# Start-up load order of the constant and per-layer vector tables, and wider weight tiles for the adaLN modulation matmuls on PE

A Trainium2 kernel in Tile, reviewed for correctness before it was run.

## The reference

~~~python
import jax, jax.numpy as jnp
from jax import lax
import numpy as np
D_MODEL = 2048
BATCH = 1
SEQ = 256
DEPTH = 2
HEAD_DIM = 64
RWKV_HEADS = 16
NSA_HEADS = 16
D_RWKV = RWKV_HEADS * HEAD_DIM
D_NSA = NSA_HEADS * HEAD_DIM
D_MIX = D_RWKV + D_NSA
DECAY_LORA = 96
AAA_LORA = 96
MV_LORA = 64
GATE_LORA = 256
GN_EPS = 64e-5
NSA_KV_HEADS = 4
NSA_KV = NSA_KV_HEADS * HEAD_DIM
CMP_BLOCK = 32
CMP_STRIDE = 16
CMP_HIDDEN = 256
SEL_BLOCK = 64
N_SELECT = 8
WINDOW = 512
Q_BLOCK = 128
ROPE_THETA = 10000.0
NEG = -1e30
FORCE = 1e4
D_FF = 4 * D_MODEL
LN_EPS = 1e-5
DN_ALPHA = (2 * DEPTH) ** 0.25
DN_BETA = (8 * DEPTH) ** -0.25
RWKV_COLS = 3 * D_RWKV + DECAY_LORA + AAA_LORA + GATE_LORA
NSA_COLS = D_NSA + 6 * NSA_KV + 3 * NSA_HEADS
IN_COLS = RWKV_COLS + NSA_COLS
kernel_name = "hymba_rwkv7_nsa_deepnorm_adaln"
def _layer_norm(x, g, b):
    xf = x.astype(jnp.float32)
    mu = xf.mean(-1, keepdims=True)
    var = jnp.mean(jnp.square(xf - mu), -1, keepdims=True)
    return ((xf - mu) * lax.rsqrt(var + LN_EPS) * g + b).astype(x.dtype)
def _rope(x, pos):
    half = HEAD_DIM // 2
    inv = ROPE_THETA ** (-jnp.arange(half, dtype=jnp.float32) / half)
    ang = pos.astype(jnp.float32)[:, None] * inv[None]
    cos = jnp.cos(ang)[None, :, None, :]
    sin = jnp.sin(ang)[None, :, None, :]
    x1, x2 = x[..., :half], x[..., half:]
    return jnp.concatenate([x1 * cos - x2 * sin, x2 * cos + x1 * sin], -1).astype(x.dtype)
def _token_shift(u):
    return jnp.pad(u, ((0, 0), (1, 0), (0, 0)))[:, :-1]
def _rwkv7_mix(u, v_first, mu, w0, w2, a0, a2, g2, k_k, k_a, r_k, lnx_g, lnx_b, v_res):
    B, T, _ = u.shape
    H, N = RWKV_HEADS, HEAD_DIM
    u = u + (_token_shift(u) - u) * mu
    r, k, v, xw, xa, xg = jnp.split(u, np.cumsum([D_RWKV] * 3 + [DECAY_LORA, AAA_LORA]).tolist(), axis=-1)
    w = -jax.nn.softplus(-(w0 + jnp.tanh(xw) @ w2)) - 0.5
    decay = jnp.exp(-jnp.exp(w.astype(jnp.float32)))
    a = jax.nn.sigmoid(a0 + xa @ a2)
    g = jax.nn.sigmoid(xg) @ g2
    if v_res is None:
        v_first = v
    else:
        v0, v1, v2 = v_res
        v = v + (v_first - v) * jax.nn.sigmoid(v0 + (v @ v1) @ v2)
    heads = lambda z: z.reshape(B, T, H, N).astype(jnp.float32)
    kk = heads(k * k_k)
    kk = kk / jnp.maximum(jnp.sqrt(jnp.sum(kk * kk, -1, keepdims=True)), 1e-12)
    k = k * (1 + (a - 1) * k_a)
    rh, kh, vh, ah, dh = heads(r), heads(k), heads(v), heads(a), heads(decay)
    def step(S, inp):
        r_t, w_t, k_t, v_t, kk_t, a_t = inp
        sa = jnp.einsum('bhvk,bhk->bhv', S, -kk_t)
        S = S * w_t[:, :, None, :] + sa[..., None] * (kk_t * a_t)[:, :, None, :] + v_t[..., None] * k_t[:, :, None, :]
        return S, jnp.einsum('bhvk,bhk->bhv', S, r_t)
    xs = tuple(jnp.moveaxis(z, 1, 0) for z in (rh, dh, kh, vh, kk, ah))
    _, o = lax.scan(step, jnp.zeros((B, H, N, N), jnp.float32), xs)
    o = jnp.moveaxis(o, 0, 1)
    mu_o = o.mean(-1, keepdims=True)
    var_o = jnp.mean(jnp.square(o - mu_o), -1, keepdims=True)
    o = ((o - mu_o) * lax.rsqrt(var_o + GN_EPS)).reshape(B, T, D_RWKV) * lnx_g + lnx_b
    bonus = jnp.sum(rh * kh * r_k, -1, keepdims=True) * vh
    o = (o + bonus.reshape(B, T, D_RWKV)) * g
    return o.astype(u.dtype), v_first
def _overlap_matrix(n_cmp, n_sel):
    pos = np.arange(n_cmp)[:, None] * CMP_STRIDE + np.arange(CMP_BLOCK)[None]
    m = ((pos // SEL_BLOCK)[..., None] == np.arange(n_sel)).sum(1) / CMP_BLOCK
    return jnp.asarray(m, jnp.float32)
def _compress(kv, pos_emb, w1, w2):
    B, T, G, N = kv.shape
    n_cmp = (T - CMP_BLOCK) // CMP_STRIDE + 1
    idx = np.arange(n_cmp)[:, None] * CMP_STRIDE + np.arange(CMP_BLOCK)[None]
    blocks = kv[:, idx] + pos_emb[:, None, :]
    blocks = jnp.transpose(blocks, (0, 3, 1, 2, 4)).reshape(B, G, n_cmp, CMP_BLOCK * N)
    return jax.nn.gelu(blocks @ w1) @ w2
def _nsa_mix(u, cmp_pos, cmp_w1, cmp_w2):
    B, T, _ = u.shape
    H, G, N = NSA_HEADS, NSA_KV_HEADS, HEAD_DIM
    HPG = H // G
    scale = N ** -0.5
    q, k_c, v_c, k_s, v_s, k_w, v_w, gate = jnp.split(u, np.cumsum([D_NSA] + [NSA_KV] * 6).tolist(), axis=-1)
    pos = jnp.arange(T)
    q = _rope(q.reshape(B, T, H, N), pos)
    k_c, k_s, k_w = (_rope(z.reshape(B, T, G, N), pos) for z in (k_c, k_s, k_w))
    v_c, v_s, v_w = (z.reshape(B, T, G, N) for z in (v_c, v_s, v_w))
    qg = q.reshape(B, T, G, HPG, N).transpose(0, 2, 3, 1, 4)
    kc = _compress(k_c, cmp_pos[0], cmp_w1[0], cmp_w2[0])
    vc = _compress(v_c, cmp_pos[1], cmp_w1[1], cmp_w2[1])
    n_cmp = kc.shape[2]
    cmask = (jnp.arange(n_cmp) * CMP_STRIDE + CMP_BLOCK - 1)[None, :] <= pos[:, None]
    s = jnp.einsum('bghtd,bgcd->bghtc', qg, kc).astype(jnp.float32) * scale
    p_cmp = jax.nn.softmax(jnp.where(cmask, s, NEG), -1) * cmask
    o_cmp = jnp.einsum('bghtc,bgcd->bghtd', p_cmp.astype(vc.dtype), vc)
    n_sel = T // SEL_BLOCK
    k_top = min(N_SELECT, n_sel)
    imp = jnp.einsum('bgtc,cs->bgts', p_cmp.sum(2), _overlap_matrix(n_cmp, n_sel))
    blk = jnp.arange(n_sel)[None]
    cur = (pos // SEL_BLOCK)[:, None]
    forced = (blk == 0) | (blk == cur) | (blk == cur - 1)
    causal = blk * SEL_BLOCK <= pos[:, None]
    imp = jnp.where(forced, FORCE, jnp.where(causal, imp, -1.0))
    _, sel_idx = lax.top_k(imp, k_top)
    ks_blocks = k_s.reshape(B, n_sel, SEL_BLOCK, G, N).transpose(0, 3, 1, 2, 4)
    vs_blocks = v_s.reshape(B, n_sel, SEL_BLOCK, G, N).transpose(0, 3, 1, 2, 4)
    kw_pad = jnp.pad(k_w, ((0, 0), (WINDOW, 0), (0, 0), (0, 0)))
    vw_pad = jnp.pad(v_w, ((0, 0), (WINDOW, 0), (0, 0), (0, 0)))
    n_q = T // Q_BLOCK
    q_blocks = qg.reshape(B, G, HPG, n_q, Q_BLOCK, N).transpose(3, 0, 1, 2, 4, 5)
    idx_blocks = sel_idx.reshape(B, G, n_q, Q_BLOCK, k_top).transpose(2, 0, 1, 3, 4)
    b_ix = jnp.arange(B)[:, None, None, None]
    g_ix = jnp.arange(G)[None, :, None, None]
    def block_attn(args):
        qi, qb, ib = args
        t = qi * Q_BLOCK + jnp.arange(Q_BLOCK)
        ksel = ks_blocks[b_ix, g_ix, ib]
        vsel = vs_blocks[b_ix, g_ix, ib]
        kpos = ib[..., None] * SEL_BLOCK + jnp.arange(SEL_BLOCK)
        smask = kpos <= t[:, None, None]
        ss = jnp.einsum('bghqd,bgqkld->bghqkl', qb, ksel).astype(jnp.float32) * scale
        ss = jnp.where(smask[:, :, None], ss, NEG).reshape(B, G, HPG, Q_BLOCK, -1)
        ps = jax.nn.softmax(ss, -1).reshape(B, G, HPG, Q_BLOCK, k_top, SEL_BLOCK)
        o_s = jnp.einsum('bghqkl,bgqkld->bghqd', ps.astype(vsel.dtype), vsel)
        start = qi * Q_BLOCK
        kw = lax.dynamic_slice_in_dim(kw_pad, start, Q_BLOCK + WINDOW, axis=1)
        vw = lax.dynamic_slice_in_dim(vw_pad, start, Q_BLOCK + WINDOW, axis=1)
        spos = start - WINDOW + jnp.arange(Q_BLOCK + WINDOW)
        wmask = (spos[None] <= t[:, None]) & (t[:, None] - spos[None] < WINDOW) & (spos[None] >= 0)
        sw = jnp.einsum('bghqd,bsgd->bghqs', qb, kw).astype(jnp.float32) * scale
        pw = jax.nn.softmax(jnp.where(wmask, sw, NEG), -1)
        o_w = jnp.einsum('bghqs,bsgd->bghqd', pw.astype(vw.dtype), vw)
        return o_s, o_w
    o_slc, o_win = lax.map(block_attn, (jnp.arange(n_q), q_blocks, idx_blocks))
    o_cmp = o_cmp.transpose(0, 3, 1, 2, 4).reshape(B, T, H, N)
    o_slc = o_slc.transpose(1, 0, 4, 2, 3, 5).reshape(B, T, H, N)
    o_win = o_win.transpose(1, 0, 4, 2, 3, 5).reshape(B, T, H, N)
    gate = jax.nn.sigmoid(gate).reshape(B, T, H, 3)
    o = gate[..., 0:1] * o_cmp + gate[..., 1:2] * o_slc + gate[..., 2:3] * o_win
    return o.reshape(B, T, D_NSA).astype(u.dtype)
def setup_inputs(seed: int = 0) -> dict:
    key = jax.random.key(seed)
    keys = iter(jax.random.split(key, 40))
    nrm = lambda shape, s: jax.random.normal(next(keys), shape, jnp.float32) * s
    unif = lambda shape, lo, hi: jax.random.uniform(next(keys), shape, jnp.float32, lo, hi)
    L, D = DEPTH, D_MODEL
    return {
        "x": nrm((BATCH, SEQ, D), 1.0),
        "c": nrm((BATCH, D), 1.0),
        "w_ada": nrm((L, D, 6 * D), 0.2 * D ** -0.5),
        "b_ada": nrm((L, 6 * D), 0.02),
        "w_in": nrm((L, D, IN_COLS), D ** -0.5),
        "rwkv_mu": unif((L, RWKV_COLS), 0.0, 1.0),
        "rwkv_w0": unif((L, D_RWKV), -6.5, -1.5),
        "rwkv_w2": nrm((L, DECAY_LORA, D_RWKV), 0.5 * DECAY_LORA ** -0.5),
        "rwkv_a0": nrm((L, D_RWKV), 0.1),
        "rwkv_a2": nrm((L, AAA_LORA, D_RWKV), 0.5 * AAA_LORA ** -0.5),
        "rwkv_g2": nrm((L, GATE_LORA, D_RWKV), GATE_LORA ** -0.5),
        "rwkv_k_k": 0.85 + nrm((L, D_RWKV), 0.05),
        "rwkv_k_a": 1.0 + nrm((L, D_RWKV), 0.05),
        "rwkv_r_k": nrm((L, RWKV_HEADS, HEAD_DIM), 0.1),
        "rwkv_lnx_g": 1.0 + nrm((L, D_RWKV), 0.05),
        "rwkv_lnx_b": nrm((L, D_RWKV), 0.02),
        "rwkv_v0": nrm((L - 1, D_RWKV), 0.1),
        "rwkv_v1": nrm((L - 1, D_RWKV, MV_LORA), D_RWKV ** -0.5),
        "rwkv_v2": nrm((L - 1, MV_LORA, D_RWKV), 0.5 * MV_LORA ** -0.5),
        "nsa_cmp_pos": nrm((L, 2, CMP_BLOCK, HEAD_DIM), 0.1),
        "nsa_cmp_w1": nrm((L, 2, CMP_BLOCK * HEAD_DIM, CMP_HIDDEN), (CMP_BLOCK * HEAD_DIM) ** -0.5),
        "nsa_cmp_w2": nrm((L, 2, CMP_HIDDEN, HEAD_DIM), CMP_HIDDEN ** -0.5),
        "w_out": nrm((L, D_MIX, D), DN_BETA * D_MIX ** -0.5),
        "ln1_g": 1.0 + nrm((L, D), 0.05),
        "ln1_b": nrm((L, D), 0.02),
        "mlp_w1": nrm((L, D, D_FF), D ** -0.5),
        "mlp_w2": nrm((L, D_FF, D), DN_BETA * D_FF ** -0.5),
        "ln2_g": 1.0 + nrm((L, D), 0.05),
        "ln2_b": nrm((L, D), 0.02),
    }
def reference(x, c, w_ada, b_ada, w_in, rwkv_mu, rwkv_w0, rwkv_w2, rwkv_a0, rwkv_a2, rwkv_g2,
              rwkv_k_k, rwkv_k_a, rwkv_r_k, rwkv_lnx_g, rwkv_lnx_b, rwkv_v0, rwkv_v1, rwkv_v2,
              nsa_cmp_pos, nsa_cmp_w1, nsa_cmp_w2, w_out, ln1_g, ln1_b, mlp_w1, mlp_w2, ln2_g, ln2_b):
    cond = jax.nn.silu(c)
    v_first = None
    for i in range(DEPTH):
        mod = cond @ w_ada[i] + b_ada[i]
        sh_m, sc_m, gt_m, sh_f, sc_f, gt_f = [m[:, None, :] for m in jnp.split(mod, 6, axis=-1)]
        h = x * (1 + sc_m) + sh_m
        u = h @ w_in[i]
        v_res = None if i == 0 else (rwkv_v0[i - 1], rwkv_v1[i - 1], rwkv_v2[i - 1])
        o_rwkv, v_first = _rwkv7_mix(u[..., :RWKV_COLS], v_first, rwkv_mu[i], rwkv_w0[i], rwkv_w2[i],
                                     rwkv_a0[i], rwkv_a2[i], rwkv_g2[i], rwkv_k_k[i], rwkv_k_a[i],
                                     rwkv_r_k[i], rwkv_lnx_g[i], rwkv_lnx_b[i], v_res)
        o_nsa = _nsa_mix(u[..., RWKV_COLS:], nsa_cmp_pos[i], nsa_cmp_w1[i], nsa_cmp_w2[i])
        y = jnp.concatenate([o_rwkv, o_nsa], axis=-1) @ w_out[i]
        x = _layer_norm(DN_ALPHA * x + (1 + gt_m) * y, ln1_g[i], ln1_b[i])
        h = x * (1 + sc_f) + sh_f
        y = jnp.square(jax.nn.relu(h @ mlp_w1[i])) @ mlp_w2[i]
        x = _layer_norm(DN_ALPHA * x + (1 + gt_f) * y, ln2_g[i], ln2_b[i])
    return x
_drawn_inputs = setup_inputs
def setup_inputs(seed=0):
    import zlib
    import numpy as np
    out = dict(_drawn_inputs(seed))
    spreads = {}
    factors = {'rwkv_w2': 8.0,
     'rwkv_a0': 6.341,
     'rwkv_k_k': 6.233,
     'rwkv_k_a': 5.112,
     'rwkv_lnx_g': 5.844,
     'rwkv_lnx_b': 8.0,
     'rwkv_v0': 8.0,
     'nsa_cmp_pos': 5.565}
    for name, (base, spread) in spreads.items():
        noise = np.random.default_rng([zlib.crc32(name.encode()), seed]).standard_normal(out[name].shape)
        drawn = base * np.exp(spread * noise) if base else spread * noise
        out[name] = __import__('jax').numpy.asarray(drawn.astype(out[name].dtype))
    for name, factor in factors.items():
        out[name] = (out[name] * factor).astype(out[name].dtype)
    return out
~~~

## The kernel before

This version passed the check below.

Parts that the change does not touch are left out, as marked.

~~~python
import math
from contextlib import ExitStack, nullcontext
import numpy as np
import concourse.bacc as bacc
import concourse.bass as bass
import concourse.tile as tile
from concourse import mybir
from concourse.bass_utils import run_bass_kernel_spmd
FT = mybir.dt.float32
FR = mybir.dt.float32r
I32 = mybir.dt.int32
AF = mybir.ActivationFunctionType
OP = mybir.AluOpType
PSUM = bass.MemoryType.PSUM
D, T, NL, FF = 2048, 256, 2, 8192
ALPHA = float((2 * NL) ** 0.25)
LN_EPS, GN_EPS = 1e-5, 64e-5
NEG = -1e30
NC_CMP = 15
NS = 20
G1 = 7
LAM = -0.5 * math.exp(-0.5)
KORD = [0, 1, 2, 3, 8, 9, 10, 11, 12, 13, 14, 15, 4, 5, 6, 7]
PAIRS = [(4 * (2 * (j // 4)) + j % 4, 4 * (2 * (j // 4) + 1) + j % 4) for j in range(8)]
# ... lines 25 to 29 left out
NV = _o
# ... lines 31 to 36 left out
NCST = _o
def constants():
# ... lines 39 to 57 left out
    put("cos", np.tile(np.cos(ang).T, (4, 1)))
    put("sin", np.tile(np.sin(ang).T, (4, 1)))
# ... lines 60 to 74 left out
def lay_out(a):
    f = np.float32
    a = {k: np.asarray(v) for k, v in a.items()}
    out = {"xT": np.ascontiguousarray(a["x"][0].T.reshape(16, 128, T).transpose(1, 0, 2)), "c": a["c"].reshape(1, D)}
    out["wada"] = np.ascontiguousarray(a["w_ada"].transpose(0, 2, 1)).reshape(NL, 96, 128, D)
    w = a["w_ada"][0]
    sel = np.array([i for g in range(8) for o in (0, D) for i in range(o + 256 * g, o + 256 * g + 256)])
    out["wad0"] = w[:, sel].reshape(8, 2, 128, 8, 512).transpose(3, 0, 2, 1, 4).reshape(64, 128, 1024)
    sel = np.array([i for g in range(12) for i in range(4096 + 512 * g, 4096 + 512 * g + 512)])
    out["wad1"] = w[:, sel].reshape(8, 2, 128, 12, 512).transpose(3, 0, 2, 1, 4).reshape(96, 128, 1024)
    out["cT"] = a["c"].reshape(16, 128).T
    RW, NB = 3520, 3520 + 1024
# ... lines 87 to 90 left out
    order += list(range(2048, 3072))
    rk = lambda p: list(range(p * 128, p * 128 + 128)) + list(range(1024 + p * 128, 1024 + p * 128 + 128))
    order += [i for p in range(4) for i in rk(p)]
    for i in (0, 1, 2, 4):
# ... lines 95 to 101 left out
    assert len(order) == 6144
    w = np.concatenate([a["w_in"], np.zeros((NL, D, 1), f)], 2)[:, :, order]
    def normal(w):
        l, k, n = w.shape
# ... lines 106 to 114 left out
    rows = list(range(1024)) + [1024 + h * 64 + d for j in range(8) for h in PAIRS[j] for d in range(64)]
    w = a["w_out"][:, np.array(rows)].reshape(NL, 16, 128, D)[:, KORD].reshape(NL, D, D)
    out["wout"] = np.concatenate([np.concatenate([normal(w[:1, :, :1024]), kout(w[1:, :, :1024], 1)], 0), normal(w[..., 1024:])], 1)
    w = a["mlp_w1"]
    out["w1"] = np.concatenate([kout(w[..., :1024], 1), normal(w[..., 1024:])], 1)
    w = a["mlp_w2"]
    out["w2"] = np.concatenate([normal(w[:, g * 2048:(g + 1) * 2048]) for g in range(4)], 1)
    ch = lambda v: v.reshape(NL, -1, 128).transpose(0, 2, 1)
    vec = np.zeros((NL, 128, NV), f)
    def put(n, v, l=slice(None)):
        o, wd = VOFF[n]
        vec[l, :, o:o + wd] = v
    put("bada", ch(a["b_ada"]))
    rcols = np.concatenate([order[:2560], order[3584:4608]])
    mu = np.concatenate([a["rwkv_mu"], np.zeros((NL, 6128 - 3520 + 1), f)], 1)[:, rcols]
    put("mu", ch(mu))
    for n, s in (("w0", "w0"), ("a0", "a0"), ("kk", "k_k"), ("ka", "k_a"), ("rk", "r_k"), ("lg", "lnx_g"), ("lb", "lnx_b")):
        put(n, ch(a["rwkv_" + s].reshape(NL, -1)))
    put("v0", a["rwkv_v0"].reshape(8, 128).T, 1)
    for n, s in (("l1g", "ln1_g"), ("l1b", "ln1_b"), ("l2g", "ln2_g"), ("l2b", "ln2_b")):
        put(n, ch(a[s]))
    out["vec"] = vec
    out["cst"] = constants()
    wa2 = np.stack([a["rwkv_w2"].reshape(NL, 96, 8, 128), a["rwkv_a2"].reshape(NL, 96, 8, 128)], 3)
    out["wa2"] = np.ascontiguousarray(wa2.transpose(0, 2, 1, 3, 4)).reshape(NL, 8, 96, 256)
    out["g2"] = np.ascontiguousarray(a["rwkv_g2"].reshape(NL, 2, 128, 8, 128).transpose(0, 3, 2, 1, 4)).reshape(NL, 8, 128, 256)
    out["v1"] = np.ascontiguousarray(a["rwkv_v1"].reshape(8, 128, 64).transpose(1, 0, 2)).reshape(128, 512)
    out["v2"] = np.ascontiguousarray(a["rwkv_v2"].reshape(64, 1024))
    out["cw1"] = np.ascontiguousarray(a["nsa_cmp_w1"].reshape(NL, 2, 4, 4, 128, 256).transpose(0, 1, 2, 4, 3, 5)).reshape(NL, 2, 4, 128, 1024)
    out["cw2"] = np.ascontiguousarray(a["nsa_cmp_w2"].reshape(NL, 2, 2, 128, 64).transpose(0, 3, 1, 2, 4)).reshape(NL, 128, 256)
    pos = a["nsa_cmp_pos"].reshape(NL, 2, 16, 2, 64).transpose(0, 4, 1, 3, 2).reshape(NL, 64, 64)
    out["pos"] = np.concatenate([pos, pos], 1)
    return {k: np.ascontiguousarray(v, dtype=f) for k, v in out.items()}
def tile_trunk(tc, ap, outT, dbg=None):
    nc = tc.nc
    V, A, G, PE, SY = nc.vector, nc.scalar, nc.gpsimd, nc.tensor, nc.sync
    with ExitStack() as ctx:
        sb = ctx.enter_context(tc.tile_pool(name="sb", bufs=1))
        psp = ctx.enter_context(tc.tile_pool(name="psp", bufs=1, space=PSUM))
        drp = ctx.enter_context(tc.tile_pool(name="drp", bufs=1, space=bass.MemoryType.DRAM))
        BUFS = {"S": 52, "OG": 4, "wf": 5, "wh": 4, "wl": 4, "UR": 8, "TM": 8, "BK": 8, "SV": 2, "QB": 5, "ZV": 2, "Us": 2, "rk": 4, "sh": 2,
                "loa": 1, "loc": 1, "sm": 1, "pc": 2, "tya": 6, "tyc": 6, "tyn": 8,}
        def st(tag, shape, dt=FT, name=None):
            if dbg is not None:
                dbg.setdefault("_sz", {})
                dbg["_sz"][tag] = max(dbg["_sz"].get(tag, 0), int(np.prod(shape[1:])) * 4 * BUFS.get(tag, 1))
            return sb.tile(shape, dt, name=name or tag, tag=tag, bufs=BUFS.get(tag, 1))
        def slab(dt=FT, name="slab"):
            return st("S", [128, T], dt, name)
        def mx(th, shape, name="mx"):
            return psp.tile(shape, FT, name=name, tag="mx" + th, bufs=1 if th in "mn" else 2)
        def accb(shape, name="acc", tag="acc"):
            return psp.tile(shape, FT, name=name, tag=tag, bufs=2)
        def tiny(th, n, dt=FT):
            return st("ty" + th, [128, n], dt)
        cst = st("cst", [128, NCST])
        SY.dma_start(cst, ap["cst"])
        cs = lambda n: cst[:, COFF[n][0]:COFF[n][0] + COFF[n][1]]
        ident = cs("ident")
        Dt = st("Dt", [128, 32, 32])
        G.memset(Dt, 0.0)
        ax_d = drp.tile([128, 16, T], FT, name="ax_d")
        v_d = [drp.tile([128, 8, T], FT, name=f"v_d{l}") for l in range(NL)]
        def mm(o, l, r, start=True, stop=True):
            return PE.matmul(o, l, r, start=start, stop=stop, skip_group_check=True)
        def dump(name, t):
            if dbg and name in dbg:
                SY.dma_start(dbg[name], t)
        def split(hi_src, lo_src=None):
            hi, lo = slab(FR, "hi"), slab(FR, "lo")
            A.copy(hi, hi_src)
            V.tensor_sub(lo, lo_src if lo_src is not None else hi_src, hi.bitcast(FT))
            return hi, lo
        def unit(src):
            wf = st("wf", [128, 1024])
            SY.dma_start(wf, src)
            out = []
            for i in range(2):
                wh, wl = st("wh", [128, 512], FR), st("wl", [128, 512], FR)
                s = slice(i * 512, i * 512 + 512)
                with tc.high_priority(1000000):
                    A.copy(wh, wf[:, s])
                    V.tensor_sub(wl, wf[:, s], wh.bitcast(FT))
                out.append((wh, wl))
            def part(o, n=128):
                s = slice(o % 512, o % 512 + n)
                return out[o // 512][0][:, s], out[o // 512][1][:, s]
            return part
        def mm3(o, w, x, first, last):
            (wh, wl), (xh, xl) = w, x
# ... lines 205 to 207 left out
        fill, done, count = [None], [0], [0]
        def block(src, u0, xs, evict, rot=False, prio=500000):
            bank = accb([128, 2, T])
            acc = bank[:, 0]
            for u in range(2):
                w = unit(src[u0 + u])
                for k in range(8):
                    mm3(acc, w(k * 128), xs[u * 8 + k], u + k == 0, u * 8 + k == 15)
# ... lines 216 to 218 left out
            with tc.high_priority(prio):
                evict(acc, bank[:, 1]) if rot else evict(acc)
        def kouter(src, u0, xs, evict):
            accs = [accb([128, 2, T], tag=t) for t in ("acc", "acc", "mxc", "mxc")]
            for kt in range(16):
                w = unit(src[u0 + kt])
                for b in range(8):
                    mm3(accs[b // 2][:, b % 2], w(b * 128), xs[kt], kt == 0 and b % 2 == 0, kt == 15)
            with tc.high_priority(500000):
                for b in range(8):
                    evict(b, accs[b // 2][:, b % 2])
        def start(src, hs, ahead, sums):
            lead = (x for g in range(1, 8) for x in ahead(g))
            n, steps, off = 0, 0, 1
            for g in range(8):
                for j, s in enumerate(sums):
                    if j % 2 == 0:
                        w = unit(src[g * len(sums) // 2 + j // 2])
                    bank = accb([128, 2, T], tag=("acc", "mxc", "mxa")[j % 3])
                    for k in range(2):
                        for i in range(2):
                            mm3(bank[:, i], w(j % 2 * 512 + k * 256 + i * 128), hs[2 * g + k], k + i == 0, k == 1)
                            n += 1
                            while steps < off + n // len(sums):
                                next(lead, None)
                                steps += 1
                    with tc.high_priority(500000):
                        if g == 0:
                            A.copy(s, bank)
                        else:
                            V.tensor_add(s, s, bank)
        def rsqrt(y, v, t):
            V.tensor_scalar(y.bitcast(I32), v.bitcast(I32), -0.5, 1597463007.0, op0=OP.mult, op1=OP.add)
            for _ in range(3):
                V.tensor_mul(t, y, y)
                V.scalar_tensor_tensor(t, t, -0.5, v, op0=OP.mult, op1=OP.mult)
                V.scalar_tensor_tensor(y, t, 1.5, y, op0=OP.add, op1=OP.mult)
        def head_rsqrt(th, sq, ind, floor):
            tp = mx(th, [128, 2, 2], "tp")
            for i in range(2):
                mm(tp[:, i], sq[:, i * 128:i * 128 + 128], ind)
            v, y, t = tiny(th, 4), tiny(th, 4), tiny(th, 4)
            V.tensor_scalar(v, tp.rearrange("p a b -> p (a b)"), floor, None, op0=OP.max)
            rsqrt(y, v, t)
            ex = st("ex" + th, [128, 4, 64])
            V.tensor_copy(ex, y[:, :, None].to_broadcast([128, 4, 64]))
            b = mx(th, [128, T], "rb")
            for i in range(2):
                PE.transpose(b[:, i * 128:i * 128 + 128], ex[:, 2 * i:2 * i + 2].rearrange("p a b -> p (a b)"), ident)
            return b
        vecs, mods, modh = [], [], st("modh", [128, 96])
        for l in range(NL):
            v = st(f"vec{l}", [128, NV])
            SY.dma_start(v, ap["vec"][l])
            vecs.append(v)
            mods.append((st(f"mod{l}", [128, 96]), modh))
        def vc(l, n, i=None, w=1):
            o, wd = VOFF[n]
            return vecs[l][:, o:o + wd] if i is None else vecs[l][:, o + i:o + i + w]
        def cond_half(h, after):
            cb, th = st("SV", [128, 1024], name="cond"), st("QB", [128, 1024], name="condt")
            src = ap["c"]
            SY.dma_start(cb, bass.AP(tensor=src.tensor, offset=src.offset + h * 1024, ap=[[0, 128], [1, 1024]]))
            A.activation(th, cb, AF.Tanh, scale=0.5)
            with tc.issue_after(after):
                V.scalar_tensor_tensor(cb, th, 1.0, cb, op0=OP.add, op1=OP.mult)
            return cb
        gate = [None]
        def ada_load(l, b, h):
            wa = st("QB", [128, 1024], name="wa")
            SY.dma_start(wa, ap["wada"][l, b, :, h * 1024:h * 1024 + 1024])
            return l, b, h, wa
        def ada_sum(l, b, h, wa, cb):
            mod, half = mods[l]
            init = vc(l, "bada", b) if h == 0 else half[:, b:b + 1]
            dst = (half if h == 0 else mod)[:, b:b + 1]
            with tc.issue_after(gate[0]) if gate[0] else nullcontext():
                V.tensor_tensor_reduce(wa, wa, cb, 0.5, init, OP.mult, OP.add, dst)
        MODG = {n: i * 16 for i, n in enumerate(("sh_m", "sc_m", "gt_m", "sh_f", "sc_f", "gt_f"))}
        def md(l, n, i=0, w=16):
            return mods[l][0][:, MODG[n] + i:MODG[n] + i + w]
        cT, cTt = st("cT", [128, 16]), tiny("n", 16)
        SY.dma_start(cT, ap["cT"])
        A.activation(cTt, cT, AF.Tanh, scale=0.5)
        V.scalar_tensor_tensor(cT, cTt, 1.0, cT, op0=OP.add, op1=OP.mult)
        V.tensor_scalar(cT, cT, 0.5, None, op0=OP.mult)
        one_sc = st("osc0", [128, 16])
        hs = []
        def ada_pe(src, u0, dst, bank, tag, n, gs):
            gv = bank([128, 512], "gv")
            for q in range(4):
                ws = []
                for u in range(4 * q // n, 4 * (q + 1) // n):
                    w = st(tag, [128, n, 512], name="wap")
                    part = src[u0 + u * n // 2].rearrange("p (a b) -> p a b", a=2)
                    SY.dma_start(w, part if n == 2 else part[:, u % 2:u % 2 + 1])
                    ws += [w[:, k] for k in range(n)]
                def part_mm(c):
                    kt = 4 * q + c
                    return mm(gv[c * 32:c * 32 + 32], cT[:, kt:kt + 1].to_broadcast([128, 32]), ws[c], q == 0, q == 3).ins
                with tc.issue_after(part_mm(3)), tc.high_priority(3000000):
                    for c in range(3):
                        part_mm(c)
                yield
            w = 512 // len(gs)
            for i, g in enumerate(gs):
                gs[i] = st(g, [128, w], name="gs")
                A.copy(gs[i], gv[:, i * w:i * w + w])
            gt = gv.rearrange("p (a b) -> p a b", a=4)
            for i in range(4):
                PE.transpose(gt[:, i], gs[i * 128 // w][:, i * 128 % w:i * 128 % w + 128], ident)
            V.tensor_reduce(dst, gt[:, :, 0:128:32], axis=mybir.AxisListType.X, op=OP.add)
        def first(g):
            m4 = tiny("n", 4)
            yield from ada_pe(ap["wad0"], 8 * g, m4, lambda *a: mx("nm"[g % 2], *a), "UR", 1, ["QN"])
            xs = []
            for kt in (2 * g, 2 * g + 1):
                xs.append(st("BK", [128, T], name="xin"))
                SY.dma_start(xs[-1], ap["xT"][:, kt])
            with tc.high_priority(2000000):
                operands(g, m4, xs)
        def operands(g, m4, xs):
            ks = slice(2 * g, 2 * g + 2)
            V.tensor_add(md(0, "sh_m")[:, ks], m4[:, 0:2], vc(0, "bada", MODG["sh_m"] + 2 * g, 2))
            V.tensor_add(md(0, "sc_m")[:, ks], m4[:, 2:4], vc(0, "bada", MODG["sc_m"] + 2 * g, 2))
            V.tensor_scalar(one_sc[:, ks], md(0, "sc_m")[:, ks], 1.0, None, op0=OP.add)
            for kt, x in zip((2 * g, 2 * g + 1), xs):
                hi, lo, h = slab(FR, "hhi"), slab(FR, "hlo"), st("sh", [128, T + 1], name="h")
                A.activation(hi, x, AF.Identity, bias=md(0, "sh_m", kt, 1), scale=one_sc[:, kt:kt + 1])
                V.tensor_scalar(h[:, :T], x, one_sc[:, kt:kt + 1], md(0, "sh_m", kt, 1), op0=OP.mult, op1=OP.add)
                V.tensor_sub(lo, h[:, :T], hi.bitcast(FT))
                hs.append((hi, lo))
        for l in range(NL):
            dv = st(f"dv", [128, 28 + 8 * 5], name="dv")
            omu, hw0, ha0, hka, omka, hv0 = dv[:, 0:28], dv[:, 28:36], dv[:, 36:44], dv[:, 44:52], dv[:, 52:60], dv[:, 60:68]
            V.tensor_scalar(omu, vc(l, "mu"), -1.0, 1.0, op0=OP.mult, op1=OP.add)
            for dst, n in ((hw0, "w0"), (ha0, "a0"), (hka, "ka"), (hv0, "v0")):
                V.tensor_scalar(dst, vc(l, n), 0.5, None, op0=OP.mult)
            V.tensor_scalar(omka, vc(l, "ka"), -0.5, 1.0, op0=OP.mult, op1=OP.add)
            win = ap["win"][l]
            def shifted(acc, b, dst):
                t = st("sh", [128, T + 1], name="sht")
                G.memset(t[:, 0:1], 0.0)
                A.mul(t[:, 1:T + 1], acc, vc(l, "mu", b))
                V.scalar_tensor_tensor(dst, acc, omu[:, b:b + 1], t[:, 0:T], op0=OP.mult, op1=OP.add)
            lora, vT, rkt = {}, [None] * 8, {}
            def ev0(b, acc):
                t = st(f"lx{b}", [128, T]) if b < 4 else slab(name="vT") if b < 12 else st("rk", [128, T])
# ... lines 367 to 383 left out
            else:
                kouter(win, 0, hs, ev0)
                for b in range(8, 12):
                    block(win, 16 + 2 * (b - 8), hs, lambda acc, b=b: ev0(b, acc))
            gp_ = mx("n", [128, 2, 64], "gp")
            for i in range(2):
# ... lines 390 to 398 left out
            if l > 0:
                v1 = st("QB", [128, 8, 64], name="v1")
                v2 = st("QB", [64, 1024], name="v2")
                SY.dma_start(v2, ap["v2"])
                SY.dma_start(v1, ap["v1"].rearrange("p (a b) -> p a b", a=8))
                pv = mx("n", [64, T], "pv1")
                for p in range(8):
# ... lines 406 to 408 left out
                for p in range(8):
                    vf = st("BK", [128, T], name="vf")
                    SY.dma_start(vf, v_d[0][:, p])
                    z = mx("nm"[p % 2], [128, T], "pv2")
                    mm(z, v2[:, p * 128:p * 128 + 128], pvs)
                    th = st("n2", [128, T])
# ... lines 415 to 419 left out
            for p in range(8):
                SY.dma_start(v_d[l][:, p], vT[p])
            mix = [None] * 16
            def rwkv_a(pi, p, r, k, H):
                vt = slab(name="vt")
                SY.dma_start(vt, v_d[l][:, pi])
                wa = st("loa", [96, 256], name="wa2")
                SY.dma_start(wa, ap["wa2"][l, pi])
                zw, za = mx("a", [128, T], "zw"), mx("a", [128, T], "za")
                mm(zw, wa[:, 0:128], lora[0][0:96])
# ... lines 430 to 449 left out
                bk = st("a9", [128, 4, 3, 64])
                c4 = lambda x: x.rearrange("p (c t) -> p c t", c=4)
                V.scalar_tensor_tensor(ta, ta, 1.0, kkn, op0=OP.add, op1=OP.mult)
                V.scalar_tensor_tensor(bk[:, :, 0], c4(ta), 0.5, c4(Pi), op0=OP.mult, op1=OP.mult)
# ... lines 454 to 458 left out
                for h, (me, ot) in enumerate(halves):
                    ur, tm = st("UR", [128, 4, 128]), st("TM", [128, 4, 128])
                    H["UR"][p][h], H["TM"][p][h] = ur, tm
                    G.memset(tm, 0.0)
                    V.tensor_mul(ur[me, :, 0:64], c4(kkn)[me], P[me, :, 0:64])
                    V.tensor_mul(ur[me, :, 64:128], c4(r)[me], P[me, :, 1:65])
                for c in range(4):
                    for h, (me, ot) in enumerate(halves):
                        mm(mts[h][:, c], bk[me, c, h:h + 2].rearrange("p a b -> p (a b)"), H["UR"][p][h][me, c])
                for h, (me, ot) in enumerate(halves):
                    ur, tm, mt = H["UR"][p][h], H["TM"][p][h], mts[h]
                    rm = cs("rmask")
                    V.tensor_mul(ur[ot], mt[ot], rm[ot, None, :].to_broadcast([64, 4, 128]))
# ... lines 472 to 494 left out
            def rwkv_b(H):
                Mu, Tt = st("QB", [128, 32, 32], name="Mu"), st("QB", [128, 32, 32], name="Tt")
                V.transpose(Mu.rearrange("p a b -> p (a b)"), Dt.rearrange("p a b -> p (a b)"))
                G.memset(Tt, 0.0)
                G.memset(Tt.rearrange("p a b -> p (a b)")[:, 0:1024:33], 1.0)
                tmp = st("Sc", [128, 256], name="fs")
                for j in range(31):
# ... lines 502 to 505 left out
                    V.tensor_sub(Tt[:, j + 1:32, 0:w], Tt[:, j + 1:32, 0:w], x)
                O1 = st("QB", [128, 32, 32], name="O1")
                V.transpose(O1.rearrange("p u t -> p t u"), Tt)
                for h in range(2):
                    for q in range(2):
                        r0 = h * 64 + q * 32
                        for p in range(4):
                            (A.copy if q == 0 else V.tensor_copy)(H["TM"][p][h][r0:r0 + 32, :, q * 32:q * 32 + 32],
                                                                 O1[r0:r0 + 32, p * 4:p * 4 + 4])
                O2 = st("QB", [128, 32, 32], name="O2")
                V.transpose(O2.rearrange("p u c -> p c u"), Tt.rearrange("p i c -> p c i"))
                for h in range(2):
                    q0, q1 = h * 64, h * 64 + 32
                    hp = mx("c", [128, 4, 4, 32], "hp")
                    for p in range(4):
                        for c in range(4):
                            mm(hp[q1:q1 + 32, p, c], H["TM"][p][h][q0:q0 + 32, c, 32:64], O2[q0:q0 + 32, p * 4 + c])
                    hsb = st("QB", [128, 4, 4, 32], name="hsb")
                    A.copy(hsb[q1:q1 + 32], hp[q1:q1 + 32])
                    xp = mx("c", [128, 4, 4, 32], "xp")
# ... lines 526 to 530 left out
            def rwkv_c(H):
                SV = H["SV"]
# ... lines 533 to 537 left out
                for c in range(4):
                    up = mx("c", [128, 4, 64], "up")
                    for p in range(4):
                        for h in range(2):
                            mm(up[h * 64:h * 64 + 64, p], H["UR"][p][h][:, c, 0:64], SV[h][:, p, c])
                    us = st("Us", [128, 4, 64])
                    A.copy(us, up)
# ... lines 545 to 548 left out
                    ZV = [st(f"ZV", [128, 4, 64]) for _ in range(2)]
# ... lines 550 to 569 left out
                    for p in range(4):
                        for h in range(2):
                            o = op[h * 64:h * 64 + 64, p]
                            mm(o, SV[h][:, p, c], H["UR"][p][h][:, c, 64:128], True, False)
                            mm(o, ZV[h][:, p], H["TM"][p][h][:, c, 64:128], False, True)
                    for p in range(4):
                        A.copy(og[p][:, c * 64:c * 64 + 64], op[:, p])
            def rwkv_out(H, half):
# ... lines 578 to 587 left out
                for p in range(4):
                    og, pi = H["og"][p], half * 4 + p
                    g2 = st("loc", [128, 256], name="g2")
                    SY.dma_start(g2, ap["g2"][l, pi])
                    ex = st("exc", [128, 2, 2, 64])
                    V.tensor_copy(ex, y.rearrange("p (a b) -> p a b", a=2)[:, :, 2 * p:2 * p + 2, None].to_broadcast([128, 2, 2, 64]))
                    rb = mx("c", [128, 2, T], "rb")
                    for i in range(2):
                        PE.transpose(rb[:, 0, i * 128:i * 128 + 128], ex[:, i].rearrange("p a b -> p (a b)"), ident)
                    mm(rb[:, 1], g2[:, 0:128], lora[2], True, False)
                    mm(rb[:, 1], g2[:, 128:256], lora[3], False, True)
                    V.tensor_mul(og, og, rb[:, 0])
                    V.tensor_scalar(og, og, vc(l, "lg", pi), vc(l, "lb", pi), op0=OP.mult, op1=OP.add)
                    V.tensor_add(og, og, H["bv"][p])
                    mix[pi] = H["bv"][p]
                    V.tensor_mul(mix[pi], og, rb[:, 1])
            def half_in(half):
                H = {"UR": [[None] * 2 for _ in range(4)], "TM": [[None] * 2 for _ in range(4)], "BK": [[None] * 2 for _ in range(4)],
                     "bv": [None] * 4, "SV": [st("SV", [128, 4, 4, 64], name="SV") for _ in range(2)],
                     "PC": st("PC", [128, 4, 4])}
                for p in range(4):
                    pi = half * 4 + p
                    for i in range(2):
                        b = 12 + 2 * pi + i
                        if l > 0 or b >= NS:
                            block(win, 2 * b if half == 0 else 2 * (b + 8), hs, lambda acc: ev0(b, acc))
                        elif b >= 16:
                            ev0(b, sums[b // 2][:, b % 2])
                    rwkv_a(pi, p, rkt.pop(2 * pi), rkt.pop(2 * pi + 1), H)
                return H
            def half_out(half, H):
                rwkv_b(H)
                rwkv_c(H)
                rwkv_out(H, half)
            def mid_ada(g):
                m4 = st("m4", [128, 4])
                if g < G1:
                    yield from ada_pe(ap["wad1"], 8 * g, m4, lambda *a: mx("m", *a), "wf", 2, ["S", "S"])
                else:
                    yield from ada_pe(ap["wad1"], 8 * g, m4, lambda *a: mx("c", *a), "UR", 1, ["QN"])
                o = 32 + 4 * g
                V.tensor_add(mods[0][0][:, o:o + 4], m4, vc(0, "bada", o, 4))
            ada_gen = (x for g in range(12 if l == 0 else 0) for x in mid_ada(g))
            def extra(n):
                for _ in range(n):
                    next(ada_gen, None)
                    done[0] += 1
            def spread(n):
                want[0] += 4 * G1 / (72 - 2 * NS)
                while done[0] < min(int(want[0]), 4 * G1):
                    extra(1)
            want = [0.0]
            fill[0] = spread if l == 0 else None
            half_out(0, half_in(0))
            def rope(acc, rp, dst):
                x = st("n1", [128, T], name="rx")
                A.copy(x, acc)
                mm(rp, cs("rot"), x, False, True)
                V.tensor_mul(x, x, cs("cos"))
                s = st("n2", [128, T], name="rsn")
                V.tensor_mul(s, rp, cs("sin"))
                V.tensor_add(dst, x, s)
            u = 40
            cin = [[None] * 2 for _ in range(2)]
            for kv in range(2):
                for gp in range(2):
                    t = slab(name="cin")
                    cin[kv][gp] = t
                    block(win, u, hs, lambda acc, rp, t=t: rope(acc, rp, t) if kv == 0 else A.copy(t, acc), True)
                    u += 2
            pos = st("pos", [128, 2, 2, 16])
            SY.dma_start(pos, ap["pos"][l].rearrange("p (a b c) -> p a b c", a=2, b=2))
            cw2 = st("cw2", [128, 2, 2, 64])
            SY.dma_start(cw2, ap["cw2"][l].rearrange("p (a b c) -> p a b c", a=2, b=2))
            kcd = st("kcd", [128, 2, 2, 16])
            G.memset(kcd, 0.0)
            vcb = st("vcb", [32, 2, 128])
            def compress_in(kv):
                kcp = st("QN", [128, 16, 4, 16], name="kcp")
                G.memset(kcp[:, :, :, NC_CMP:16], 0.0)
                for g in range(4):
                    rows = slice((g % 2) * 64, (g % 2) * 64 + 64)
                    for jj in range(2):
                        src = cin[kv][g // 2]
                        s = bass.AP(tensor=src.tensor, offset=src[rows, jj:jj + 1].offset, ap=[[src.ap[0][0], 64], [2, 16], [16, NC_CMP]])
                        V.tensor_add(kcp[jj * 64:jj * 64 + 64, :, g, 0:NC_CMP], s, pos[rows, kv, jj, :, None].to_broadcast([64, 16, NC_CMP]))
                return kcp
            def compress(kv, kcp):
                hid = mx("n", [128, 256], "hid")
                for q in range(4):
                    w = st("wf", [128, 4, 256], name="cw1")
                    SY.dma_start(w, ap["cw1"][l, kv, q].rearrange("p (a b) -> p a b", a=4))
                    for j in range(4):
                        o = j % 2 * 64
# ... lines 682 to 712 left out
            for br in range(2):
                for gp in range(2):
                    t = slab(name="Kd")
                    Kd[br][gp] = t
                    block(win, u, hs, lambda acc, rp, t=t: rope(acc, rp, t), True)
                    u += 2
                compress(br, kcp)
# ... lines 720 to 738 left out
            for i in range(2):
                Vt.append([slab(name="Vt") for _ in range(2)])
                for a in range(2):
                    A.copy(Vt[i][a], va[i][:, a * T:a * T + T])
            last_ins, last_max = [None], [None]
            def attend(j, q):
# ... lines 745 to 747 left out
                for i in range(2):
                    mm(s[:, i].rearrange("p a b -> p (a b)"), q[:, i * 128:i * 128 + 128], kcd[:, gp].rearrange("p a b -> p (a b)"))
                mask = lambda n: cs(n).rearrange("p (a b) -> p a b", a=2)[:, :, None, :].to_broadcast([128, 2, 2, 16])
                V.tensor_add(pc, s, mask("cadd"))
                pv = pc
                m, sm = tiny("n", 4), tiny("n", 4)
                m4 = m.rearrange("p (a b) -> p a b", a=2)
                V.tensor_reduce(m4, pv, axis=mybir.AxisListType.X, op=OP.max)
                V.tensor_sub(pv, pv, m4[:, :, :, None].to_broadcast([128, 2, 2, 16]))
                A.activation(pv, pv, AF.Exp, scale=0.125)
                s4 = sm.rearrange("p (a b) -> p a b", a=2)
# ... lines 759 to 773 left out
                for br in range(2):
                    ss = [mx("a", [128, 384], "sc") for _ in range(2)]
                    score = lambda h, c, n: mm(ss[h][:, c:c + n], q[rows[h], c:c + 128], Kd[br][gp][rows[h], 0:n])
                    ins = score(0, 0, 128).ins
                    if last_max[0]:
                        tc.add_manual_dep(ins, last_max[0].name, mybir.DependencyInfo(mybir.DependencyClass.Sync, mybir.DependencyReason.DATA), reason="pair")
# ... lines 780 to 783 left out
                    P = st("a9" if br else "sm", [128, 2, 384], name="P")
# ... lines 785 to 797 left out
                    for i in range(2):
# ... lines 799 to 804 left out
                        last_ins[0] = (A.copy if i == 0 else V.tensor_copy)(pts, pt).ins
                        out = lambda h: mm(o[rows[h], 128 * i:T], Vt[i][br][:, gp * 128 + h * 64:gp * 128 + h * 64 + 64], pts[:, h], False, i == 1)
                        with tc.issue_after(out(0).ins), tc.high_priority(3000000):
                            out(1)
                mix[8 + j] = q
                A.copy(q, o)
            for j in range(8):
                q = st("rk" if j < 4 else "S", [128, T], name="q")
                block(win, u, hs, lambda acc, rp: rope(acc, rp, q), True)
                u += 2
                attend(j, q)
# ... lines 816 to 820 left out
            if dbg:
                for j in range(16):
                    if f"mixh{l}" in dbg:
                        SY.dma_start(dbg[f"mixh{l}"][:, j], mix[j][0].bitcast(FT))
                        SY.dma_start(dbg[f"mixl{l}"][:, j], mix[j][1].bitcast(FT))
            def norm_start():
                return {"t": [], "s0": None, "sd": None, "sq": None}
# ... lines 828 to 835 left out
            def norm_add(N, t):
                m = len(N["t"])
                N["t"].append(t)
                if m == 1:
                    N["s0"] = st("a1", [128, T], name="s0")
# ... lines 841 to 865 left out
            def keep_warm(ins, n):
                idle = mx("c", [128, T], "idle")
                with tc.issue_after(ins):
                    for _ in range(n):
                        mm(idle, ident, cst[:, 0:T])
            def norm_end(N, emit, last=False):
                with tc.high_priority(3000000):
# ... lines 873 to 886 left out
                    AB = mx("m", [128, 2, 2, 128], "AB")
# ... lines 888 to 890 left out
                    if not last:
                        keep_warm(ins, 3)
                fl = lambda x: x.rearrange("p a b -> p (a b)")
                A_, B_ = fl(AB[:, 0]), fl(AB[:, 1])
                if last:
# ... lines 896 to 917 left out
            def modulated(m, xn, dv4, hs):
                hi, lo, h = slab(FR, "hhi"), slab(FR, "hlo"), st("sh", [128, T + 1], name="h")
                A.activation(hi, xn, AF.Identity, bias=dv4[:, 1, m:m + 1], scale=dv4[:, 0, m:m + 1])
                V.tensor_scalar(h[:, :T], xn, dv4[:, 0, m:m + 1], dv4[:, 1, m:m + 1], op0=OP.mult, op1=OP.add)
                hs.append((hi, lo))
                return V.tensor_sub(lo, h[:, :T], hi.bitcast(FT))
            ada_todo = [(0, b) for b in range(80, 96)] + [(1, b) for b in range(76)] if l == 0 else [(1, b) for b in range(76, 96)]
# ... lines 925 to 938 left out
            N = norm_start()
# ... lines 940 to 970 left out
            N = norm_start()
# ... lines 972 to 1020 left out
def kernel(**inputs):
    arrays = lay_out(inputs)
    nc = bacc.Bacc("TRN2", target_bir_lowering=False, num_devices=1, dynamic_dma_scratch_size=1024)
    aps = {n: nc.dram_tensor("in_" + n, a.shape, FT, kind="ExternalInput").ap() for n, a in arrays.items()}
    outT = nc.dram_tensor("outT", (128, 16, T), FT, kind="ExternalOutput").ap()
# ... lines 1026 to 1031 left out
~~~

## The change

The change lets the first modulation weights reach SBUF sooner by queueing the `cst` and `vec` table loads behind the first weight pair instead of at the head of the SP queue. `ada_pe` fires the loads once, through `load_tables`, in its first quarter. It also moves the modulation weights that used half-width `UR` tiles into full-width `QB` tiles, so that each DMA brings a whole [128, 1024] unit and the number of DMAs halves. The arithmetic is meant to stay the same.

~~~diff
--- before.py
+++ after.py
@@ -167,9 +167,8 @@
             return psp.tile(shape, FT, name=name, tag=tag, bufs=2)
         def tiny(th, n, dt=FT):
             return st("ty" + th, [128, n], dt)
         cst = st("cst", [128, NCST])
-        SY.dma_start(cst, ap["cst"])
         cs = lambda n: cst[:, COFF[n][0]:COFF[n][0] + COFF[n][1]]
         ident = cs("ident")
         Dt = st("Dt", [128, 32, 32])
         G.memset(Dt, 0.0)
@@ -267,11 +266,9 @@
                 PE.transpose(b[:, i * 128:i * 128 + 128], ex[:, 2 * i:2 * i + 2].rearrange("p a b -> p (a b)"), ident)
             return b
         vecs, mods, modh = [], [], st("modh", [128, 96])
         for l in range(NL):
-            v = st(f"vec{l}", [128, NV])
-            SY.dma_start(v, ap["vec"][l])
-            vecs.append(v)
+            vecs.append(st(f"vec{l}", [128, NV]))
             mods.append((st(f"mod{l}", [128, 96]), modh))
         def vc(l, n, i=None, w=1):
             o, wd = VOFF[n]
             return vecs[l][:, o:o + wd] if i is None else vecs[l][:, o + i:o + i + w]
@@ -302,18 +299,24 @@
         A.activation(cTt, cT, AF.Tanh, scale=0.5)
         V.scalar_tensor_tensor(cT, cTt, 1.0, cT, op0=OP.add, op1=OP.mult)
         V.tensor_scalar(cT, cT, 0.5, None, op0=OP.mult)
         one_sc = st("osc0", [128, 16])
+        def load_tables():
+            SY.dma_start(cst, ap["cst"])
+            for l in range(NL):
+                SY.dma_start(vecs[l], ap["vec"][l])
+        tables = [load_tables, None]
         hs = []
         def ada_pe(src, u0, dst, bank, tag, n, gs):
             gv = bank([128, 512], "gv")
             for q in range(4):
                 ws = []
                 for u in range(4 * q // n, 4 * (q + 1) // n):
                     w = st(tag, [128, n, 512], name="wap")
-                    part = src[u0 + u * n // 2].rearrange("p (a b) -> p a b", a=2)
-                    SY.dma_start(w, part if n == 2 else part[:, u % 2:u % 2 + 1])
+                    SY.dma_start(w, src[u0 + u].rearrange("p (a b) -> p a b", a=2))
                     ws += [w[:, k] for k in range(n)]
+                if tables[0]:
+                    tables.pop(0)()
                 def part_mm(c):
                     kt = 4 * q + c
                     return mm(gv[c * 32:c * 32 + 32], cT[:, kt:kt + 1].to_broadcast([128, 32]), ws[c], q == 0, q == 3).ins
                 with tc.issue_after(part_mm(3)), tc.high_priority(3000000):
@@ -329,9 +332,9 @@
                 PE.transpose(gt[:, i], gs[i * 128 // w][:, i * 128 % w:i * 128 % w + 128], ident)
             V.tensor_reduce(dst, gt[:, :, 0:128:32], axis=mybir.AxisListType.X, op=OP.add)
         def first(g):
             m4 = tiny("n", 4)
-            yield from ada_pe(ap["wad0"], 8 * g, m4, lambda *a: mx("nm"[g % 2], *a), "UR", 1, ["QN"])
+            yield from ada_pe(ap["wad0"], 8 * g, m4, lambda *a: mx("nm"[g % 2], *a), "QB", 2, ["QN"])
             xs = []
             for kt in (2 * g, 2 * g + 1):
                 xs.append(st("BK", [128, T], name="xin"))
                 SY.dma_start(xs[-1], ap["xT"][:, kt])
@@ -623,9 +626,9 @@
                 m4 = st("m4", [128, 4])
                 if g < G1:
                     yield from ada_pe(ap["wad1"], 8 * g, m4, lambda *a: mx("m", *a), "wf", 2, ["S", "S"])
                 else:
-                    yield from ada_pe(ap["wad1"], 8 * g, m4, lambda *a: mx("c", *a), "UR", 1, ["QN"])
+                    yield from ada_pe(ap["wad1"], 8 * g, m4, lambda *a: mx("c", *a), "QB", 2, ["QN"])
                 o = 32 + 4 * g
                 V.tensor_add(mods[0][0][:, o:o + 4], m4, vc(0, "bada", o, 4))
             ada_gen = (x for g in range(12 if l == 0 else 0) for x in mid_ada(g))
             def extra(n):
~~~

## The check

The check is the build for the chip, then a run in the instruction-level simulator with its race detector on. The run must end, and the outputs must be finite and agree with the reference within bounds. The ways it can end:

A. it passes
B. a data race: two accesses to the same memory (SBUF, PSUM or DRAM) that nothing orders, a PSUM bank conflict among them
C. a semaphore race: a wait that different increments can meet, or an increment or clear that is not ordered with a wait and can change what the wait sees
D. deadlock or hang: instructions wait on each other for ever, whether the build finds the cycle, the simulator stops, or the run times out
E. NaN or inf turns up in an output or on the way
F. wrong values: finite, but they differ from the reference by more than the check allows
G. a read of memory that was never written or still holds another tile's data, or an access out of bounds
H. the build refuses the kernel: no space, an operand or instruction that the hardware rules do not allow, or a check of the builder such as low-precision accumulation
I. the chip stops the program with an error

## The review, before the run

**Deferred tables: program order of first read and first write.** Tile builds its dependencies from the order in which instructions are traced. A read depends only on writes traced before it. Formerly `SY.dma_start(v, ap["vec"][l])` was traced beside the allocation, ahead of every use. Now the only writer is `load_tables`, and its only caller is `ada_pe`, through `tables.pop(0)()`.

`ada_pe` is a generator, so nothing in it runs until `first(0)` is stepped.
- Between `def operands` and `for l in range(NL):` the listing is continuous, and no call to `first` stands there.
- The first step can therefore come only inside the l = 0 trip, in the omitted part after `def ev0`.
- That same trip opens with `V.tensor_scalar(omu, vc(l, "mu"), -1.0, 1.0, ...)`.
- Next come four halvings of `vc(l, n)` for `w0`, `a0`, `ka` and `v0`, and then `omka` from `vc(l, "ka")`.

All six are VectorE reads of `vecs[0]`, traced before any write of that tile. They get no read-after-write edge to the DMA. At best the later DMA is ordered after them as write-after-read, which is the wrong direction. A tile also receives its slot at its first write, so `vec0` has no contents, and perhaps no address, when `omu` is computed.

If the build lets this through, the simulator sees a read of bytes never written, filled with NaN. `omu` then feeds `shifted`, and `hw0`, `ha0`, `hka` and `omka` are set up for the RWKV path, so the values matter. Nothing recomputes `dv` for layer 0 after the load. This is the place that deserves the least trust.

**Other users of the tables.**
- `ident = cs("ident")` only makes a slice and reads nothing.
- The transposes at the end of `ada_pe` come after `load_tables`, which fires at q = 0. Safe.
- `operands` reads `bada` after all four quarters. Safe.
- The layer 1 reads of `vecs[1]` come after the load. Safe.
- The `cT` preparation uses neither table. Safe.

**One-shot trigger.** `tables = [load_tables, None]`. After the pop, `tables[0]` is `None`, so the load happens exactly once and no IndexError follows.

**Index check for n = 2.** In quarter q, u runs over 2q and 2q + 1, and the source is `src[u0 + u]`. Tile u holds kt = 2u and 2u + 1, so `ws[c]` is kt = 4q + c, as before. `u0 = 8 * g` with u up to 7 covers the 64 rows of `wad0` and the 96 rows of `wad1`. The old n = 2 path for `wf` used `u * n // 2`, which equals u, so it is unchanged.

**Space.** [128, 2, 512] fp32 is 4 KiB per partition. `QB` tiles are already [128, 1024], so the SBUF total does not grow.

**QB slots.** There are five slots, and each quarter takes two and frees them after its four matmuls. `rwkv_b` takes at most five at a time (`Mu`, `Tt`, `O1`, `O2`, `hsb`), and in layer 0 none of them needs a `mid_ada` result. No cycle is visible, though the callers of the late `mid_ada` groups are omitted, so a small deadlock risk remains.

**PSUM and semaphores.** The `gv` banks, start flags and column groups are untouched. Tile generates the semaphores, and the change adds no manual one.

**Numerics.** The products and their order are identical, so the only threat is the missing table data.

**Which report comes first.** The six reads are among the earliest vector work. An unwritten-read report should precede any NaN at an output. A refusal at build for a tile without a slot is the main alternative.

Chances: A 5%, B 2%, C 1%, D 6%, E 7%, F 2%, G 68%, H 8%, I 1%.
Forecast: G

## The result

The version read memory that it had not written, or went out of bounds.

~~~text
RuntimeError: Attempt to read data for sbuf tensor vec0_70 (id: 9) accessed memory that's uninitialized
~~~

## The repair

A later version passed the same check. Against the failing version:

~~~diff
--- before.py
+++ after.py
@@ -348,22 +348,25 @@
             for kt, x in zip((2 * g, 2 * g + 1), xs):
                 hi, lo, h = slab(FR, "hhi"), slab(FR, "hlo"), st("sh", [128, T + 1], name="h")
                 A.activation(hi, x, AF.Identity, bias=md(0, "sh_m", kt, 1), scale=one_sc[:, kt:kt + 1])
                 V.tensor_scalar(h[:, :T], x, one_sc[:, kt:kt + 1], md(0, "sh_m", kt, 1), op0=OP.mult, op1=OP.add)
                 V.tensor_sub(lo, h[:, :T], hi.bitcast(FT))
                 hs.append((hi, lo))
         for l in range(NL):
             dv = st(f"dv", [128, 28 + 8 * 5], name="dv")
             omu, hw0, ha0, hka, omka, hv0 = dv[:, 0:28], dv[:, 28:36], dv[:, 36:44], dv[:, 44:52], dv[:, 52:60], dv[:, 60:68]
-            V.tensor_scalar(omu, vc(l, "mu"), -1.0, 1.0, op0=OP.mult, op1=OP.add)
-            for dst, n in ((hw0, "w0"), (ha0, "a0"), (hka, "ka"), (hv0, "v0")):
-                V.tensor_scalar(dst, vc(l, n), 0.5, None, op0=OP.mult)
-            V.tensor_scalar(omka, vc(l, "ka"), -0.5, 1.0, op0=OP.mult, op1=OP.add)
+            def derive():
+                V.tensor_scalar(omu, vc(l, "mu"), -1.0, 1.0, op0=OP.mult, op1=OP.add)
+                for dst, n in ((hw0, "w0"), (ha0, "a0"), (hka, "ka"), (hv0, "v0")):
+                    V.tensor_scalar(dst, vc(l, n), 0.5, None, op0=OP.mult)
+                V.tensor_scalar(omka, vc(l, "ka"), -0.5, 1.0, op0=OP.mult, op1=OP.add)
+            if l > 0:
+                derive()
             win = ap["win"][l]
             def shifted(acc, b, dst):
                 t = st("sh", [128, T + 1], name="sht")
                 G.memset(t[:, 0:1], 0.0)
                 A.mul(t[:, 1:T + 1], acc, vc(l, "mu", b))
                 V.scalar_tensor_tensor(dst, acc, omu[:, b:b + 1], t[:, 0:T], op0=OP.mult, op1=OP.add)
             lora, vT, rkt = {}, [None] * 8, {}
             def ev0(b, acc):
                 t = st(f"lx{b}", [128, T]) if b < 4 else slab(name="vT") if b < 12 else st("rk", [128, T])
@@ -372,18 +375,19 @@
                     lora[b] = t
                 elif b < 12:
                     vT[b - 4] = t
                 else:
                     rkt[b - 12] = t
             if l == 0:
                 with tc.manual_schedule(engines={PE.engine}):
                     for _ in first(0):
                         pass
+                    derive()
                     sums = [st("TM", [128, 2, T], name="sum") for _ in range(6)]
                     pair = st("SV", [128, 2, 2, T], name="sum")
                     sums += [pair[:, 0], pair[:, 1]] + [st("TM", [128, 2, T], name="sum") for _ in range(2)]
                     start(win, hs, first, sums)
                 for b in range(16):
                     ev0(b, sums[b // 2][:, b % 2])
             else:
                 kouter(win, 0, hs, ev0)
                 for b in range(8, 12):
~~~

## Which parts matter

Each of these was run through the same check:

- only the part of the repair at lines 357 to 360 (from `V.tensor_scalar(omu, vc(l, "mu"), -1.0, 1.0, op0=OP.mult, op1=OP.add)`) of the failing version: was refused by the build ("  line 1032, in kernel: with tile.TileContext(nc) as tc:")

## Why

The fault is an order of tracing. The change removes `SY.dma_start(v, ap["vec"][l])` from beside the allocation of `vec0`. The only remaining writer is `SY.dma_start(vecs[l], ap["vec"][l])` inside `load_tables`, and only `ada_pe` calls that, through `tables.pop(0)()`.

`ada_pe` is a generator, and so is `first`, so nothing in them runs until `first(0)` is stepped. The repair's listing shows where that happens: `for _ in first(0):` stands in the `l == 0` branch, after `def ev0`. The l = 0 trip has by then already traced its opening lines:
- `V.tensor_scalar(omu, vc(l, "mu"), -1.0, 1.0, op0=OP.mult, op1=OP.add)`
- four halvings of `w0`, `a0`, `ka` and `v0`
- `V.tensor_scalar(omka, vc(l, "ka"), -0.5, 1.0, op0=OP.mult, op1=OP.add)`

These are six VectorE reads of `vecs[0]`, traced when no write of it existed. Tile can make a read wait only for a write it has already seen. The later DMA can only be ordered after these reads, never before them. The simulator therefore reaches a read of `vec0` while its bytes are unwritten, and stops with "Attempt to read data for sbuf tensor vec0_70 (id: 9) accessed memory that's uninitialized". The message names the tensor, not the instruction. Every other printed read of `vecs[0]` is traced after the load, so one of these six is the reader. `omu` comes first in code.

The repair wraps the six instructions in `derive()`. It calls `derive()` at the old place only when `l > 0`, and for layer 0 directly after the loop that exhausts `first(0)`. By then `load_tables` has been traced, so each read gets a real dependency on the DMA. `shifted` reads `omu`; its calls stand in omitted lines, most likely in `ev0`, and the printed calls of `ev0` for layer 0 come after `derive()`. Layer 1 may keep the old place, because `load_tables` loads both layers' vectors during layer 0. This cures the fault; the loads stay deferred and the derived values come from loaded data.

Both parts of the repair are needed. The part at lines 357 to 360 alone was refused by the build. It takes the early reads away, but then nothing writes `dv` in layer 0, although `shifted` reads `omu`. That is the likely ground for the refusal. The printed text shows only the `with tile.TileContext(nc) as tc:` line, so the ground is inferred. The second part alone was not run; it would call a name that is not defined.

The other edits of the change have nothing to do with the fault. The move from `UR` to `QB` tiles, the index `src[u0 + u]` and the deferred load of `cst` all remain in the version that passed. `cst` escapes because its first reads, the transposes by `ident` at the end of `ada_pe`, are traced after the load.

The evidence does not settle why the build accepted a read of `vec0` traced before its first write, or whether the deferred loads save time.

## On a chip

Yes, very likely: nothing makes VectorE wait for the `vec0` load, so `omu`, `hw0`, `ha0`, `hka` and `omka` would be computed from whatever bytes SBUF held, and layer 0's RWKV part would come out wrong without an error. This rests on the order of reads and write in the code; no chip run is shown.

## The review in hindsight

The review named the fault, the tensor and the letter. The deciding step was to treat `ada_pe` as a generator and ask when its body first runs: "The first step can therefore come only inside the l = 0 trip, in the omitted part after `def ev0`". The repair's listing confirms that place. Setting it against the `omu` line that opens the same trip put the read before the write.

It also judged correctly that an unwritten-read report would precede any NaN at an output, and that the index and numeric changes were sound. It kept a build refusal as the main alternative for a tile read before it has a slot; the build accepted this version.

One small gap is real. The count of `QB` slots lists the tiles of `ada_pe` and `rwkv_b` but leaves out other printed users of that tag: `condt` in `cond_half`, `wa` in `ada_load`, and `v1` and `v2` in layer 1. It did no harm, since the repaired version keeps the `QB` tiles and passes.

## What to carry to other kernels

When a load is moved later in a Tile kernel, list every read of that tile in the order in which the code traces them, and check that the new load is traced before the first. A load placed inside a generator or closure is traced when a step or call reaches it, not where it is defined. Include small derived values prepared at the head of a loop: here the constants table and layer 1's vectors were safe, and layer 0's vectors were not.
